# A change to a kernel

A Trainium2 kernel in raw Bass. Each change is traced through the code before it is run; then its result is given, and at the end why.

## The inputs

From the reference program:

~~~python
D_MODEL = 1024
BATCH = 1
SEQ = 512
DEPTH = 1
MEM_LEN = 256
HG_HEADS = 4
HG_KEY_DIM = 128
HG_VAL_DIM = 128
HG_KW = HG_HEADS * HG_KEY_DIM
HG_VW = HG_HEADS * HG_VAL_DIM
HG_CHUNK = 64
ATT_Q_HEADS = 8
ATT_KV_HEADS = 2
ATT_GROUP = ATT_Q_HEADS // ATT_KV_HEADS
ATT_HEAD_DIM = 64
ATT_QW = ATT_Q_HEADS * ATT_HEAD_DIM
ATT_KVW = ATT_KV_HEADS * ATT_HEAD_DIM
WINDOW = 128
ATT_BLOCK = 128
ROPE_THETA = 500000.0
ROT_DIM = ATT_HEAD_DIM // 4
MEM_HEADS = 4
MEM_HEAD_DIM = D_MODEL // MEM_HEADS
D_FF = 2816
CONV_WIDTH = 3
NORM_EPS = 1e-6
IN_SPLITS = (HG_KW, HG_KW, HG_KW, HG_VW, HG_VW, ATT_QW, ATT_KVW, ATT_KVW, D_MODEL, D_MODEL)
IN_COLS = sum(IN_SPLITS)
SPLIT_IDX = [int(c) for c in np.cumsum(IN_SPLITS)[:-1]]
DEPTH_2 = 2
N_EVEN = (DEPTH_2 + 1) // 2
N_ODD = DEPTH_2 // 2
POOL_WINDOWS = (2, 4, 8, 16)
POOL_GROUPS = len(POOL_WINDOWS)
POOL_DIM = D_MODEL // 2
POOL_GROUP_DIM = POOL_DIM // POOL_GROUPS
MLA_HEADS = 8
QK_NOPE_DIM = D_MODEL // 16
Q_BLOCK = 128
def setup_inputs(seed=0):
    out = dict(first_inputs(seed))
    for name, value in second_inputs(seed + 1).items():
        if name != "x":
            out[name + "_2"] = value
    return out
def setup_inputs(seed=0):
    import zlib
    import numpy as np
    out = dict(_drawn_inputs(seed))
    spreads = {}
    factors = {'norm_mix': 3.517,
     'hg_norm': 5.359,
     'attn_sink': 64.0,
     'norm_mem': 8.0,
     'norm_mem_kv': 8.0,
     'norm_ffn': 2.682,
     'conv_b': 7.71,
     'a_q_a_norm_2': 8.0,
     'a_kv_a_norm_2': 5.766,
     'a_q_head_norm_2': 8.0,
     'a_k_head_norm_2': 8.0,
     'ffn2_norm_2': 7.688,
     'a_pool_scale_2': 7.448}
    for name, (base, spread) in spreads.items():
        noise = np.random.default_rng([zlib.crc32(name.encode()), seed]).standard_normal(out[name].shape)
        drawn = base * np.exp(spread * noise) if base else spread * noise
        out[name] = __import__('jax').numpy.asarray(drawn.astype(out[name].dtype))
    for name, factor in factors.items():
        out[name] = (out[name] * factor).astype(out[name].dtype)
    return out
~~~

## The kernel

This version passes the check below. Parts that the changes do not touch are left out, as marked.

~~~python
from contextlib import ExitStack
import numpy as np
import concourse.bass as bass
from concourse import mybir
F32 = mybir.dt.float32
F32R = mybir.dt.float32r
U8 = mybir.dt.uint8
I32 = mybir.dt.int32
ALU = mybir.AluOpType
ACT = mybir.ActivationFunctionType
AX = mybir.AxisListType
P = 128
S = 512
# ... lines 14 to 18 left out
HEADS = 4
HK = 128
BLK = S // P
WIN_HEADS, WIN_KV, WIN_D = 8, 2, 64
WIN_TILES = WIN_HEADS // 2
# ... lines 24 to 69 left out
def row(tensor, i):
    if isinstance(i, int):
        return tensor[:, i, :]
    return tensor[:, bass.ds(i, 1), :].rearrange("p a n -> p (a n)")
# ... lines 74 to 79 left out
def build(nc, stream, x_in, mem_in, pos_in, par_in, const_in, out):
    ctx = ExitStack()
    with ctx:
# ... lines 83 to 87 left out
            return at[0] - nbytes
        def place(name, offset, shape, dt=F32):
            return nc.alloc_sbuf_tensor_at(name, shape, dt, offset=offset)
        H_AT, XH_AT, XL_AT = take(KT * TILE), take(KT * TILE), take(KT * TILE)
        W_AT = [take(4 * CW) for _ in range(6)]
        HID = take(2 * FT * TILE)
        TMP = take(2 * 4 * (S + 8) + 2 * TILE)
        def hid(tile):
            return HID + TILE * tile
        h = place("h", H_AT, [P, KT, S])
        x_hi = place("x_hi", XH_AT, [P, KT, S], F32R)
        x_lo = place("x_lo", XL_AT, [P, KT, S], F32R)
        stage = [place(f"stage{i}", W_AT[i], [P, CW]) for i in range(2)]
        w_hi = [place(f"w_hi{i}", W_AT[2 + i], [P, CW], F32R) for i in range(2)]
        w_lo = [place(f"w_lo{i}", W_AT[4 + i], [P, CW], F32R) for i in range(2)]
        gate_b = place("gate_b", TMP, [P, 2, S + 8])
        up_b = place("up_b", TMP + 2 * 4 * (S + 8), [P, 2, S])
        rstd = place("rstd", take(TILE), [P, S])
        ssum = place("ssum", take(TILE), [P, S])
        sq = place("sq", take(TILE), [P, S])
        par = place("par", take(4 * NPAR), [P, NPAR])
        const2 = place("const2", take(4 * 2 * P), [P, 2 * P])
        ident, ones = const2[:, 0:P], const2[:, P:2 * P]
        small = place("small", take(4 * 64), [P, 64])
        ls_mask = place("ls_mask", take(7 * P), [P, 7, P], U8)
        ROPE = take(2 * TILE)
        rope_c = place("rope_c", ROPE, [P, S])
        rope_s = place("rope_s", ROPE + TILE, [P, S])
        assert at[0] <= 229344
        f_hi = place("f_hi", HID, [P, FT, S], F32R)
        f_lo = place("f_lo", hid(FT), [P, FT, S], F32R)
        qf = place("qf", hid(0), [P, 12, S])
        v_nat = place("v_nat", hid(12), [P, BLK, HEADS * HK])
        g_silu = place("g_silu", hid(16), [P, HEADS, S])
        late = place("late", hid(4), [P, 4, S])
        late_att = place("late_att", hid(8), [P, 4, S])
        rec_hi = place("rec_hi", hid(26), [P, HEADS, S], F32R)
        rec_lo = place("rec_lo", hid(30), [P, HEADS, S], F32R)
        att_hi = place("att_hi", hid(34), [P, WIN_TILES, S], F32R)
        att_lo = place("att_lo", hid(38), [P, WIN_TILES, S], F32R)
        mrg_hi = place("mrg_hi", hid(12), [P, KT, S], F32R)
        mrg_lo = place("mrg_lo", hid(0), [P, KT, S], F32R)
        QQ = [place(f"QQ{e}", hid(20 if e == 0 else 34), [P, 2, S]) for e in range(2)]
        KK = [place(f"KK{e}", hid(22 if e == 0 else 36), [P, 2, S]) for e in range(2)]
        TA = [place(f"TA{e}", hid(24 if e == 0 else 38), [P, 2, S // 2]) for e in range(2)]
        TB = [place(f"TB{e}", hid(25 if e == 0 else 39), [P, 2, S // 4]) for e in range(2)]
        KC = [sq, ssum]
        A = [place(f"A{e}", hid(40) if e == 0 else TMP, [P, BLK, S]) for e in range(2)]
        qa = place("qa", hid(0), [P, WIN_TILES, S])
        k_f = place("k_f", TMP, [P, S])
        w_s = [place(f"w_s{e}", XH_AT + 3 * e * TILE, [P, 3, S]) for e in range(2)]
        w_pT = [place(f"w_pT{e}", XH_AT + (6 + 3 * e) * TILE, [P, 3, S]) for e in range(2)]
        w_o = [place(f"w_o{e}", TMP + (1 + e) * TILE, [P, BLK, P]) for e in range(2)]
        rot_t = place("rot_t", hid(23), [P, S])
        v_f, va = place("v_f", hid(24), [P, S]), place("va", hid(14), [P, BLK, P])
        band = place("band", hid(12), [P, 384])
        wa_const_r = place("wa_const_r", hid(15), [P, 6 * P], F32R)
        band_r, eye_r = wa_const_r[:, 0:640], wa_const_r[:, 640:768]
        k_z = [place(f"k_z{p}", hid(17 + p), [P, S]) for p in range(2)]
        pos_i = place("pos_i", hid(34), [P, S], I32)
        ang = place("ang", hid(35), [P, S])
        turns = place("turns", hid(36), [P, S])
        mask_f = place("mask_f", hid(38), [P, 7, P])
        sq8 = place("sq8", hid(0), [P, KT, S])
        r_diag = place("r_diag", hid(42), [P, BLK, P])
        sq_b = place("sq_b", ROPE, [P, 2, S])
        both_sum = up_b[:, 0, :]
        r_col = small[:, 48:52]
        mem_raw = place("mem_raw", XH_AT + 12 * TILE, [P, KT, MEM])
        mem_hi = place("mem_hi", hid(20), [P, KT, MEM], F32R)
        mem_lo2 = [place("mem_lo0", hid(24), [P, KT // 2, MEM], F32R), place("mem_lo1", hid(42), [P, KT // 2, MEM], F32R)]
        mem_r, mem_t = rope_c[:, 0:MEM], rope_s[:, :].rearrange("p (a n) -> p a n", a=2)
        def mem_lo(k):
            return mem_lo2[k // 4][:, k % 4]
        km_hi = place("km_hi", hid(0), [P, KT, MEM], F32R)
        km_lo = place("km_lo", hid(4), [P, KT, MEM], F32R)
        vm_hi = place("vm_hi", hid(8), [P, 2, D], F32R)
        vm_lo = place("vm_lo", hid(12), [P, 2, D], F32R)
        qm = place("qm", ROPE, [P, 2, S])
        qm_hi = [place(f"qm_hi{e}", hid(24 - 8 * e), [P, 2, S], F32R) for e in range(2)]
        qm_lo = [place(f"qm_lo{e}", hid(26 - 8 * e), [P, 2, S], F32R) for e in range(2)]
        m_p = [place(f"m_p{e}", hid(20 + 2 * e), [P, BLK, MEM]) for e in range(2)]
        pm_hi = place("pm_hi", TMP, [P, 2, S], F32R)
        pm_lo = place("pm_lo", TMP + 2 * TILE, [P, 2, S], F32R)
        mo_hi = place("mo_hi", hid(28), [P, KT, S], F32R)
        mo_lo = place("mo_lo", hid(36), [P, KT, S], F32R)
        PAD = 8
        u_p = place("u_p", hid(0), [P, 4, PAD + S])
        lat = place("lat", hid(5), [P, 6, S])
        lat_hi = place("lat_hi", hid(11), [P, 5, S], F32R)
        lat_lo = place("lat_lo", hid(16), [P, 5, S], F32R)
        lat_q2 = place("lat_q2", hid(21), [P, 5, S])
        lat_r = place("lat_r", hid(29), [P, 2, S])
        pl_hi = place("pl_hi", hid(21), [P, 4, S], F32R)
        pl_lo = place("pl_lo", hid(25), [P, 4, S], F32R)
        win = place("win", hid(36), [P, 7, PAD + S])
        cnt = place("cnt", TMP, [P, 4, 16])
        v_mla = place("v_mla", hid(29), [P, BLK, MLA_HEADS * MLA_V])
        t5 = place("t5", hid(31), [P, S])
        pc2 = place("pc2", hid(33), [P, 2 * P + 224])
        causal, twice, sel = pc2[:, 0:P], pc2[:, P:2 * P], pc2[:, 2 * P:2 * P + 224]
        rope = place("rope", ROPE, [P, S])
        ident_r, causal_r = place("ident_r", ROPE + TILE, [P, P], F32R), place("causal_r", ROPE + TILE + 4 * P, [P, P], F32R)
        cat_hi = [place("cat_hi0", hid(36), [P, 4, S], F32R), place("cat_hi1", hid(20), [P, 4, S], F32R)]
        cat_lo = [place("cat_lo0", hid(40), [P, 4, S], F32R), place("cat_lo1", hid(25), [P, 4, S], F32R)]
        q_h = place("q_h", XH_AT, [P, MLA_HEADS, S])
        k_h = place("k_h", XL_AT, [P, MLA_HEADS, S])
        hd_q = [place(f"hd_q{e}", hid(tile), [P, S]) for e, tile in enumerate((34, 35, 8, 9))]
        hd_r, rq = sq, rstd[:, 0:4 * MLA_HEADS]
# ... lines 197 to 228 left out
        ls_o, ls_sq, ls_ss, ls_std, ls_norm, ls_hi, rec_ready = (sem("ls_o"), sem("ls_sq"), sem("ls_ss"), sem("ls_std"),
                                                                 sem("ls_norm"), sem("ls_hi"), sem("rec_ready"))
        const_landed, wa_const_ready, kv_done, rot_step = (
            sem("const_landed"), sem("wa_const_ready"), sem("kv_done"), sem("rot_step"))
# ... lines 233 to 240 left out
            sem("mem_landed"), sem("mem_sq_ready"), sem("mem_stat"), sem("mem_std"), sem("mem_n"), sem("mem_hi_ready"), sem("mem_ready"))
        mem_kv, qm_hi_ready, qm_ready, pm_hi_ready = (
            sem("mem_kv"), sem("qm_hi_ready"), sem("qm_ready"), sem("pm_hi_ready"))
        ma_scores, ma_max, ma_exp, ma_den, ma_p, ma_turned, ma_pT, ma_o, ma_hi, mo_ready = (
            sem("ma_scores"), sem("ma_max"), sem("ma_exp"), sem("ma_den"), sem("ma_p"), sem("ma_turned"), sem("ma_pT"),
            sem("ma_o"), sem("ma_hi"), sem("mo_ready"))
        rope2_landed, lat_sq, lat_stat, lat_std, lat_recip, lat_n, lat_hi_ready, lat_ready = (
            sem("rope2_landed"), sem("lat_sq"), sem("lat_stat"), sem("lat_std"), sem("lat_recip"), sem("lat_n"), sem("lat_hi_ready"), sem("lat_ready"))
        pool_scaled = sem("pool_scaled")
        u_pad, pool_step, pl_hi_ready, pl_ready, mla_tile, cat0_hi, cat0_ready = (
            sem("u_pad"), sem("pool_step"), sem("pl_hi_ready"), sem("pl_ready"), sem("mla_tile"), sem("cat0_hi"), sem("cat0_ready"))
        mla_const, t5_ready, kr_sum, kr_copied = sem("mla_const"), sem("t5_ready"), sem("kr_sum"), sem("kr_copied")
        hd_sq, hd_stat, hd_std, hd_rstd = sem("hd_sq"), sem("hd_stat"), sem("hd_std"), sem("hd_rstd")
        rq_turned = sem("rq_turned")
        hd_rhi_ready, hd_rsplit, la_spread, la_norm = sem("hd_rhi_ready"), sem("hd_rsplit"), sem("la_spread"), sem("la_norm")
        la_scores, la_max, la_exp, la_den, la_turned, la_pT, la_pT_act, la_o, la_ot, la_back, la_hi, cat1_ready = (
            sem("la_scores"), sem("la_max"), sem("la_exp"), sem("la_den"), sem("la_turned"), sem("la_pT"), sem("la_pT_act"),
            sem("la_o"), sem("la_ot"), sem("la_back"), sem("la_hi"), sem("cat1_ready"))
        cu_pad, cu_ready, cv_step, cz_ready, cc_hi_ready, cc_ready = (
            sem("cu_pad"), sem("cu_ready"), sem("cv_step"), sem("cz_ready"), sem("cc_hi_ready"), sem("cc_ready"))
        out_done = sem("out_done")
        def pc(name, i, n=1):
            k = COL[name] + i
            return par[:, k:k + n] if isinstance(k, int) else par[:, bass.ds(k, n)]
        def cc(name, n):
            return const_in[:, CCOL[name]:CCOL[name] + n]
        UPS = {f"up{i}": i for i in range(5)}
        FOLLOWED = {
            "mix_out": "norm_mem", "mem_o": "norm_ffn", "down0": "both", "down1": "mix_0",
            "a_out": "ffn2_0", "down2": "ffn1_1", "down3": "mix_1", "c_out": "ffn2_1", "down4": None}
        SCALE = {"mix_out": 1.0, "mem_o": 1.0, "down0": 1.0, "down1": 0.5, "a_out": 1.0, "down2": 0.5, "down3": 0.5,
                 "c_out": 1.0, "down4": 0.5}
        XR0, _n = {}, 0
        for name in RESIDUALS:
            XR0[name] = KT + _n
            _n += KT if FOLLOWED[name] else 0
        STATS = ["mix_out", "mem_o", "down0", "renorm", "down1", "a_out", "down2", "down3", "c_out"]
        NS0 = {name: 1 + i for i, name in enumerate(STATS)}
        MLA_LAST = [7, 12, 19]
        def mla_done(engine, i):
            if i in MLA_LAST:
                engine.wait_ge(chunk_done, C0["mla"] + MLA_LAST.index(i) + 1)
            else:
                engine.wait_ge(mla_tile, i + 1 - sum(m < i for m in MLA_LAST))
        SCORE_BANKS = [[3], [2, 0], [1]]
        KEY_SQUARE = [0, 2, 3, 1]
        SPREAD_AT = {2: [0, 1], 3: [2, 3], 4: [4], 5: [5], 6: [6], 7: [7]}
        CAUSAL_AT = {4: (0, 0), 3: (1, 0), 1: (1, 3 * P), 2: (2, 0)}
        TURNED_AT = {0: (2, 0), 1: (0, 0), 2: (1, 0), 3: (2, 2 * P)}
        TURNED_OF = {b: range(max(b - 1, 0), min(b + 2, BLK)) for b in range(BLK)}
        WINDOW_BANKS = [[2, 3, 4], [0, 1, 5]]
# ... lines 292 to 298 stand in the diff
            if j < 2:
                return h[:, 4 * j:4 * j + 2, :], h[:, 4 * j + 2:4 * j + 4, :]
            return late[:, 2 * j - 4:2 * j - 2, :], late_att[:, 2 * j - 4:2 * j - 2, :]
        def gate_home(it, i):
            return gates(2 * it + i // 2)[i % 2]
        def ls_level(it, level, e):
            w = 1 << (level - 1)
            odd, even = (TA[e], S // 2), (TB[e], S // 4)
            new, old = (odd, even) if level % 2 else (even, odd)
            base, pitch = (rows(qf, it * 4 + (2 * e + 4), 2), S) if w == 1 else (old[0][:, :, :], old[1])
            return w, S // (2 * w), base, pitch, new
        def walk(engine, n, body, first=0):
            with engine.Fori(first, n) as it:
                body(it)
        block = ctx.enter_context(nc.Block())
        @block.sync
        def _(sp):
            def load(c, slot):
                src = stream[c] if isinstance(c, int) else stream[bass.ds(c, 1)].rearrange("a p n -> p (a n)")
                sp.dma_start(stage[slot][:, :], src).then_inc(landed[slot], 16)
            for i in range(4):
                at = slice(i * S, (i + 1) * S)
                sp.dma_start(h[:, 2 * i:2 * i + 2, :], x_in[:, 2 * i:2 * i + 2, :]).then_inc(x_landed[i], 16)
                sp.dma_start(stage[0][:, at], stream[0][:, at]).then_inc(x_landed[i], 16)
            load(1, 1)
            def two(i):
                for s in range(2):
                    sp.wait_ge(lo_ready, i * 2 + s - 1)
                    load(i * 2 + s, s)
            walk(sp, CHUNKS // 2, two, 1)
            if CHUNKS % 2:
                sp.wait_ge(lo_ready, CHUNKS - 2)
                load(CHUNKS - 1, (CHUNKS - 1) % 2)
            for m in range(KT):
                sp.wait_ge(acc_evac, T0["down4"] + m + 1)
                sp.dma_start(out[:, m, :], h[:, m, :]).then_inc(out_done, 16)
            sp.wait_ge(out_done, 16 * KT)
        @block.scalar
        def _(act):
            def split_hi(c):
                n, reg = c
                if isinstance(reg, int) and n + reg >= CHUNKS:
                    return
                slot = n % 2
                act.wait_ge(landed[slot], reg * 8 + 16 * (n // 2 + slot))
                if n >= 2:
                    act.wait_ge(chunk_done, reg + (n - 1))
                act.activation(w_hi[slot][:, :], stage[slot][:, :], ACT.Copy).then_inc(hi_ready, 1)
            def stat(n, bias_scale=1.0 / D):
                act.wait_ge(stat_done, n + 1)
                act.activation(ssum[:, :], ps[:, 4, :], ACT.Sqrt, bias=pc("eps", 0), scale=bias_scale).then_inc(std_ready, 1)
            def residual(name):
# ... lines 351 to 353 left out
                def step(it):
                    for pair in range(2):
                        for k in range(per // 2):
                            split_hi((c0 + 2 + pair * (per // 2) + k, it * per))
                        for e in range(2):
                            m = 2 * pair + e
                            if gain:
                                act.wait_ge(acc_evac, it * 4 + t0 + m + 1)
                                act.activation(row(x_hi, it * 4 + m), row(h, it * 4 + m), ACT.Copy,
                                               scale=pc(gain, it * 4 + m)).then_inc(x_hi_ready, 1)
                            if name == "down0":
                                act.wait_ge(both_ss, past(it * 4 + m))
                                act.activation(sq_b[:, e, :], row(h, it * 4 + m), ACT.Square,
# ... lines 367 to 372 left out
            def up(name):
                c0, t0, f0, conv = C0[name], T0[name], FT * UPS[name], name == "up0"
                def step(it):
# ... lines 376 to 384 left out
                    for e in range(2):
                        act.wait_ge(prod_ready, it * 2 + f0 + e + 1)
                        act.activation(row(f_hi, it * 2 + e), up_b[:, e, :], ACT.Copy).then_inc(f_hi_ready, 1)
# ... lines 388 to 426 left out
            def ls_tail(it):
# ... lines 428 to 473 left out
                for e in range(2):
                    act.wait_ge(ls_norm, it * 8 + 4 * e + 4)
                    act.activation(row(rec_hi, it * 2 + e), TA[e][:, :, :].rearrange("p a n -> p (a n)"), ACT.Copy).then_inc(ls_hi, 1)
# ... lines 477 to 499 left out
            act.wait_ge(rot_step, 3 * (ROTATED.index("k") + 1))
            act.activation(k_z[1][:, :], k_f[:, :], ACT.Copy, scale=pc("kv_half", 1)).then_inc(k_padded, 1)
# ... lines 502 to 504 left out
            for v in range(WIN_HEADS):
# ... lines 506 to 508 left out
                if v == 0:
                    act.wait_ge(va_turned, 1)
                    act.activation(va[:, :, :], ps[:, 6, :].rearrange("p (a n) -> p a n", a=BLK), ACT.Copy).then_inc(va_ready, 1)
# ... lines 512 to 700 left out
            def conv_mix(it):
                for j in range(2):
                    for k in range(3):
                        split_hi((c0 + 2 + 3 * j + k, it * 6))
                    for e in range(2):
                        act.wait_ge(cz_ready, it * 4 + 2 * j + e + 1)
                        act.activation(row(cc_hi, it * 4 + 2 * j + e), cv[:, e, :], ACT.Copy).then_inc(cc_hi_ready, 1)
# ... lines 708 to 713 left out
        def _(dve):
            for at_start in (rec_ready, mo_ready, mrg_ready, f_ready):
                dve.sem_inc(at_start, 1)
            def split_lo(c):
# ... lines 718 to 722 left out
                dve.tensor_tensor(w_lo[slot][:, :], stage[slot][:, :], w_hi[slot][:, :].bitcast(F32),
                                  ALU.subtract).then_inc(lo_ready, 1)
# ... lines 725 to 728 left out
            def residual(name):
# ... lines 730 to 732 left out
                def step(it):
                    for pair in range(2):
# ... lines 735 to 739 left out
                        for e in range(2):
                            m = 2 * pair + e
                            hm = row(h, it * 4 + m)
# ... lines 743 to 746 left out
                        for e in range(2):
                            m = 2 * pair + e
                            if gain:
                                dve.wait_ge(x_hi_ready, it * 4 + (r0 + m + 1))
                                dve.scalar_tensor_tensor(row(x_lo, it * 4 + m), row(h, it * 4 + m), pc(gain, it * 4 + m),
                                                         row(x_hi, it * 4 + m).bitcast(F32), ALU.mult, ALU.subtract).then_inc(x_ready, 1)
# ... lines 753 to 757 left out
            def up(name):
                c0, t0, f0, conv = C0[name], T0[name], FT * UPS[name], name == "up0"
                def step(it):
# ... lines 761 to 781 left out
                    for e in range(2):
                        dve.wait_ge(f_hi_ready, it * 2 + (f0 + e + 1))
                        dve.tensor_tensor(row(f_lo, it * 2 + e), up_b[:, e, :], row(f_hi, it * 2 + e).bitcast(F32), ALU.subtract).then_inc(f_ready, 1)
                walk(dve, FT // 2, step)
            def first_piece(c, i):
                at = slice(i * S, (i + 1) * S)
                dve.wait_ge(hi_ready if i == 3 else first_hi, c + 1 if i == 3 else 3 * c + i + 1)
                dve.tensor_tensor(w_lo[c][:, at], stage[c][:, at], w_hi[c][:, at].bitcast(F32),
                                  ALU.subtract).then_inc(lo_ready if i == 3 else first_lo, 1)
            dve.wait_ge(par_landed, 32)
            for i in range(4):
                for k in range(2 * i, 2 * i + 2):
                    dve.wait_ge(x_hi_ready, k + 1)
                    dve.scalar_tensor_tensor(x_lo[:, k, :], h[:, k, :], pc("norm_mix", k), x_hi[:, k, :].bitcast(F32),
                                             ALU.mult, ALU.subtract).then_inc(x_ready, 1)
# ... lines 797 to 814 left out
            link(dve.tensor_tensor(lb, a0, t8, ALU.subtract), lb_step)
            dve.tensor_tensor(om, a1, t8, ALU.subtract).then_inc(lb_step, 1)
# ... lines 817 to 826 left out
            dve.wait_ge(lb_exp, 2)
            link(dve.tensor_tensor(t8, lb, om, ALU.add), lb_step)
            link(dve.reciprocal(t8, t8), lb_step)
            link(dve.tensor_tensor(lb, lb, t8, ALU.mult), lb_step)
            link(dve.tensor_scalar(om, lb, -1.0, 1.0, ALU.mult, ALU.add), lb_step)
            def qf_step(it):
                for j in range(2):
                    dve.wait_ge(chunk_done, it * 2 + (c0 + j + 1))
                    for e in range(2):
                        dve.tensor_tensor(row(qf, it * 4 + 2 * j + e), ps[:, (t0 + 2 * j + e) % 4, :], rstd[:, :], ALU.mult).then_inc(acc_evac, 1)
                    split_lo((c0 + j + 2, it * 2))
            walk(dve, 3, qf_step, 1)
            dve.tensor_tensor(r_diag[:, :, :], rstd[:, :].rearrange("p (a n) -> p a n", a=BLK), free(ident, 0, [[0, BLK], [1, P]]),
                              ALU.mult).then_inc(r_col_step, 1)
            dve.wait_ge(r_col_step, 1)
            dve.tensor_reduce(r_col, r_diag[:, :, :], AX.X, ALU.add).then_inc(r_col_step, 1)
            two_pi = 2.0 * np.pi
            p1 = 6.28125
            p2 = float(np.float32(np.round((two_pi - p1) * 2.0 ** 22) / 2.0 ** 22))
            p3 = float(np.float32(two_pi - p1 - p2))
            big = 1.5 * 2.0 ** 23
            top = 3.1415925
            dve.wait_ge(mask_landed, 16)
            link(dve.tensor_copy(ls_mask[:, :, :], mask_f[:, :, :]), lb_step)
            dve.wait_ge(pos_landed, 16)
            link(dve.tensor_copy(ang[:, :], pos_i[:, :]), lb_step)
            link(dve.tensor_scalar(ang[:, :], ang[:, :], pc("inv_freq", 0), None, ALU.mult), lb_step)
            link(dve.tensor_scalar(turns[:, :], ang[:, :], 1.0 / two_pi, None, ALU.mult), lb_step)
            link(dve.tensor_scalar(turns[:, :], turns[:, :], big, None, ALU.add), lb_step)
            link(dve.tensor_scalar(turns[:, :], turns[:, :], -big, None, ALU.add), lb_step)
            for part in (p1, p2, p3):
                link(dve.scalar_tensor_tensor(ang[:, :], turns[:, :], -part, ang[:, :], ALU.mult, ALU.add), lb_step)
            link(dve.tensor_scalar(turns[:, :], ang[:, :], float(np.pi / 2), -two_pi, ALU.is_gt, ALU.mult), lb_step)
            link(dve.scalar_tensor_tensor(turns[:, :], ang[:, :], float(np.pi / 2), turns[:, :], ALU.add, ALU.add), lb_step)
            dve.tensor_scalar(ang[:, :], ang[:, :], top, -top, ALU.min, ALU.max).then_inc(trig, 1)
            dve.tensor_scalar(turns[:, :], turns[:, :], top, -top, ALU.min, ALU.max).then_inc(trig, 1)
            dve.wait_ge(r_col_step, 2)
            for j in range(2):
                dve.wait_ge(chunk_done, C0["v"] + j + 1)
                for b in range(BLK):
                    ins = dve.tensor_scalar(v_nat[:, b, j * PAIR:(j + 1) * PAIR],
                                            ps[:, (T0["v"] + 2 * j + b // 2) % 4, (b % 2) * PAIR:(b % 2 + 1) * PAIR],
                                            r_col[:, b:b + 1], HK ** -0.5, ALU.mult, ALU.mult)
                    if b % 2:
                        ins.then_inc(acc_evac, 1)
                split_lo((C0["v"] + j + 2, 0))
                if j == 0:
                    dve.wait_ge(qf_act, 2)
                    for i in range(8):
                        dve.tensor_scalar(qf[:, 4 + i, :], qf[:, 4 + i, :], om[:, i:i + 1], lb[:, i:i + 1], ALU.mult, ALU.add).then_inc(f_ready1, 1)
            dve.wait_ge(rope1_ready, 2)
            dve.tensor_scalar(rope_s[:, :], rope_s[:, :], pc("rot_sign", 0), None, ALU.mult).then_inc(rope1_ready, 1)
            dve.wait_ge(f_ready1, 8)
            def recurrent_lo(it):
                for e in range(2):
                    dve.wait_ge(ls_hi, it * 2 + e + 1)
                    dve.tensor_tensor(row(rec_lo, it * 2 + e), TA[e][:, :, :].rearrange("p a n -> p (a n)"),
                                      row(rec_hi, it * 2 + e).bitcast(F32), ALU.subtract).then_inc(rec_ready, 1)
            def ls_heads(it):
                def init(e):
                    f = 2 * e + 4
                    dve.wait_ge(ls_o, past(it * 2))
                    fb, ff = row(qf, it * 4 + f), row(qf, it * 4 + f + 1)
                    q = row(qf, it * 2 + e)
                    dve.tensor_tensor(QQ[e][:, 0, :], q, fb, ALU.mult)
                    dve.tensor_tensor(QQ[e][:, 1, :], q, ff, ALU.mult)
                    dve.tensor_scalar(KK[e][:, 1, :], ff, -1.0, 1.0, ALU.mult, ALU.add).then_inc(ls_init, 1)
                    dve.tensor_scalar(KK[e][:, 0, :], fb, -1.0, 1.0, ALU.mult, ALU.add).then_inc(ls_init, 1)
                    dve.wait_ge(ls_init, it * 4 + 2 * e + 2)
                    dve.tensor_tensor(A[e][:, 3, :], KK[e][:, 0, :], KK[e][:, 1, :], ALU.add).then_inc(ls_ops, 1)
                def update(level, e):
                    w, nb, base, pitch, (new, npitch) = ls_level(it, level, e)
                    k4 = free(KK[e][:, :, :], w, [[2 * w, nb], [S - w, 2], [1, w]])
                    tk = free(base, 0, [[2, nb], [pitch + 1, 2], [0, w]])
                    dve.wait_ge(ls_scores, it * 2 * LEVELS + (2 * level + e + 1))
                    dve.wait_ge(ls_diag, it * 16 + (min(2 * (level - 1), 14) + e + 1))
                    ins = dve.tensor_tensor(k4, k4, tk, ALU.mult)
                    if w < S // 4:
                        a = free(base, 0, [[pitch, 2], [2, nb]])
                        b = free(base, 1, [[pitch, 2], [2, nb]])
                        ins = dve.tensor_tensor(free(new[:, :, :], 0, [[npitch, 2], [1, nb]]), a, b, ALU.mult)
                    ins.then_inc(ls_ops, 1)
                for e in range(2):
                    init(e)
                c, t = C0["gla"] + 6 * it, T0["gla"] + 12 * it
                dve.wait_ge(chunk_done, c + 1)
                for e in range(2):
                    dve.tensor_tensor(row(g_silu, it * 2 + e), ps[:, (t + e) % 4, :], rstd[:, :], ALU.mult).then_inc(acc_evac, 1)
                split_lo((c + 2, 0))
                def gate_out(i):
                    dve.wait_ge(chunk_done, c + 2 + i)
                    b = (t + 2 + 2 * i) % 4
                    dve.tensor_tensor(gate_home(it, i), ps[:, b:b + 2, :], free(rstd[:, :], 0, [[0, 2], [1, S]]), ALU.mult).then_inc(acc_evac, 2)
                for level in range(9):
                    for e in range(2):
                        a_diag = free(A[e][:, :, :], 0, [[S + P, BLK], [1, P]])
                        bank = 4 + 2 * e + level % 2
                        s4 = ps[:, bank, :].rearrange("p (a n) -> p a n", a=BLK)
                        if level == 0:
                            dve.wait_ge(ls_scores, it * 2 * LEVELS + (e + 1))
                            dve.tensor_tensor(a_diag, s4, free(ident, 0, [[0, BLK], [1, P]]), ALU.mult).then_inc(ls_diag, 1)
                            continue
                        update(level, e)
                        if level < 8:
                            dve.copy_predicated(a_diag, free(ls_mask[:, level - 1, :], 0, [[0, BLK], [1, P]]), s4).then_inc(ls_diag, 1)
                        if level % 2 == 0 and e == 0:
                            gate_out(level // 2 - 1)
                    if level and level % 2 == 0:
                        split_lo((c + 2 + level // 2, 0))
                for e in range(2):
                    o = TA[e][:, :, :].rearrange("p a n -> p (a n)")
                    r = KK[e][:, 1, :]
                    dve.wait_ge(ls_std, it * 2 + e + 1)
                    dve.reciprocal(r, r).then_inc(ls_norm, 1)
                    dve.wait_ge(ls_norm, it * 8 + 4 * e + 1)
                    dve.tensor_tensor(o, ps[:, 5 + 2 * e, :], r, ALU.mult).then_inc(ls_norm, 1)
                    dve.wait_ge(ls_norm, it * 8 + 4 * e + 2)
                    dve.tensor_scalar(o, o, pc("hg_norm", it * 2 + e), None, ALU.mult).then_inc(ls_norm, 1)
                    dve.wait_ge(ls_norm, it * 8 + 4 * e + 3)
                    dve.wait_ge(g_ready, it + 1)
                    dve.tensor_tensor(o, o, row(g_silu, it * 2 + e), ALU.mult).then_inc(ls_norm, 1)
                dve.wait_ge(chunk_done, c + 6)
                for e in range(2):
                    dve.tensor_tensor(row(qa, it * 2 + e), ps[:, (t + 10 + e) % 4, :], rstd[:, :], ALU.mult).then_inc(acc_evac, 1)
                if it == 0:
                    split_lo((c + 7, 0))
                    recurrent_lo(it)
            ls_heads(0)
            ls_heads(1)
            def partners(i, target):
                dve.wait_ge(rope1_ready, 3)
                if i:
                    dve.wait_ge(rot_step, 3 * i)
                for low, high in ((0, WIN_D), (WIN_D, 0)):
                    ins = dve.tensor_tensor(rot_t[low:low + WIN_D, :], target[high:high + WIN_D, :], rope_s[high:high + WIN_D, :], ALU.mult)
                ins.then_inc(rot_step, 1)
            def turned_by(i, target):
                dve.wait_ge(rot_step, 3 * i + 1)
                dve.tensor_tensor(target, target, rope_c[:, :], ALU.mult).then_inc(rot_step, 1)
                dve.wait_ge(rot_step, 3 * i + 2)
                dve.tensor_tensor(target, target, rot_t[:, :], ALU.add).then_inc(rot_step, 1)
            def rotate(i, target):
                partners(i, target)
                turned_by(i, target)
            def maxima(v):
                j, p = v // 2, v % 2
                mx, nm = small[:, 56 + 4 * p:60 + 4 * p], small[:, 4 * p:4 * p + 4]
                for bank, blocks in enumerate(WINDOW_ORDER):
                    dve.wait_ge(wa_scores, 3 * v + bank + 1)
                    for n in blocks:
                        b, c = WINDOW_AT[n]
                        w = len(WINDOW_OF[n]) * P
                        ins = dve.tensor_reduce(mx[:, n:n + 1], ps[:, WINDOW_BANKS[p][b], c:c + w], AX.X, ALU.max)
                ins.then_inc(wa_max, 1)
                dve.wait_ge(wa_max, 2 * v + 1)
                dve.tensor_scalar(nm, mx, pc("sink", j + 4 * p), -1.0, ALU.max, ALU.mult).then_inc(wa_max, 1)
            def denominators(v):
                p = v % 2
                d, es, rd = small[:, 8 + 4 * p:12 + 4 * p], small[:, 16 + 4 * p:20 + 4 * p], small[:, 24 + 4 * p:28 + 4 * p]
                dve.wait_ge(wa_exp, v + 1)
                if v >= 2:
                    dve.wait_ge(wa_ot, v - 1)
                dve.tensor_tensor(rd, d, es, ALU.add).then_inc(wa_den, 1)
                dve.wait_ge(wa_den, 2 * v + 1)
                dve.reciprocal(rd, rd).then_inc(wa_den, 1)
            def turned(v):
                p = v % 2
                b0 = WINDOW_BANKS[p][0]
                dve.wait_ge(wa_turned, v + 1)
                dve.tensor_copy(w_pT[p][:, 0:2, 0:384], ps[:, b0:b0 + 2, 0:384]).then_inc(wa_pT, 1)
            def out_divided(v):
                j, p = v // 2, v % 2
                half = slice(WIN_D * p, WIN_D * (p + 1))
                dve.wait_ge(wa_o, v + 1)
                dve.wait_ge(wa_den, 2 * v + 2)
                dve.tensor_tensor(w_o[j % 2][:, :, half], ps[:, 6, :].rearrange("p (a n) -> p a n", a=BLK)[:, :, half],
                                  free(small[:, 24 + 4 * p:28 + 4 * p], 0, [[1, BLK], [0, WIN_D]]), ALU.mult).then_inc(wa_ot, 1)
            def out_lo(j):
                dve.wait_ge(wa_hi, j + 1)
# ... lines 1006 to 1020 stand in the diff
            for v in range(WIN_HEADS):
                denominators(v)
                turned(v)
                if v:
                    out_divided(v - 1)
# ... lines 1026 to 1031 stand in the diff
                if v in (0, 2):
                    partners(3 + v // 2, qa[:, 2 + v // 2, :])
                if v in (1, 3):
                    turned_by(3 + v // 2, qa[:, 2 + v // 2, :])
                if v >= 3 and v % 2:
                    out_lo(v // 2 - 1)
            out_divided(WIN_HEADS - 1)
            out_lo(3)
            def mem_normed(k):
                if k >= 2:
                    dve.wait_ge(mem_ready, k - 1)
                dve.scalar_tensor_tensor(mem_t[:, k % 2, :], mem_raw[:, k, :], pc("norm_mem_kv", k), mem_r, ALU.mult, ALU.mult).then_inc(mem_n, 1)
            def mem_rest(k):
                dve.wait_ge(mem_hi_ready, k + 1)
                dve.tensor_tensor(mem_lo(k), mem_t[:, k % 2, :], mem_hi[:, k, :].bitcast(F32), ALU.subtract).then_inc(mem_ready, 1)
            c0, t0 = C0["merge"], T0["merge"]
            for i, (j, side) in enumerate(BRANCHES):
                gate = gates(j)
                if side == 0:
                    dve.wait_ge(branch_done, j + 1)
                else:
                    dve.wait_ge(chunk_done, c0 + j + 1)
                dve.wait_ge(gate_sig, 1 if j < 2 else 2)
                for e in range(2):
                    dve.tensor_tensor(gate[side][:, e, :], gate[side][:, e, :], ps[:, (t0 + 2 * i + e) % 4, :], ALU.mult).then_inc(acc_evac, 1)
                if side == 1:
                    split_lo((c0 + j + 2, 0))
                    for e in range(2):
                        dve.wait_ge(acc_evac, t0 + 2 * i + e + 1)
                        dve.tensor_tensor(gate[1][:, e, :], gate[1][:, e, :], gate[0][:, e, :], ALU.add).then_inc(mrg_sum, 1)
                    for e in range(2):
                        dve.wait_ge(mrg_hi_ready, 2 * j + e + 1)
                        dve.tensor_tensor(mrg_lo[:, 2 * j + e, :], gate[1][:, e, :], mrg_hi[:, 2 * j + e, :].bitcast(F32), ALU.subtract).then_inc(mrg_ready, 1)
            dve.wait_ge(mem_std, 1)
            dve.reciprocal(mem_r, mem_r).then_inc(mem_std, 1)
            dve.wait_ge(mem_std, 2)
            mem_normed(0)
            for k in range(KT):
                if k + 1 < KT:
                    mem_normed(k + 1)
                mem_rest(k)
            dve.wait_ge(x_back, 32)
            residual("mix_out")
            def mem_chunks(name, to, hi):
                c0, t0, n0 = C0[name], T0[name], 0 if name == "mem_k" else 4
                def step(it):
                    for j in range(2):
                        b = (t0 + 2 * j) % 4
                        i = it * 2 + j
                        dve.wait_ge(mem_kv, i + n0 + 1)
                        dve.wait_ge(chunk_done, i + (c0 + 1))
                        dve.tensor_tensor(to(i), ps[:, b:b + 2, 0:MEM], hi(i).bitcast(F32), ALU.subtract).then_inc(acc_evac, 2)
                        split_lo((c0 + j + 2, it * 2))
                walk(dve, 2, step)
            mem_chunks("mem_k", lambda i: rows(km_lo, i * 2, 2), lambda i: rows(km_hi, i * 2, 2))
            mem_chunks("mem_v", lambda i: vm_lo[:, :, bass.ds(i * PAIR, PAIR)], lambda i: vm_hi[:, :, bass.ds(i * PAIR, PAIR)])
            norm_rstd(NS0["mix_out"])
            c2, t2 = C0["mem_q"], T0["mem_q"]
# ... lines 1090 to 1095 left out
            def q_rest(u):
                dve.wait_ge(acc_evac, t2 + 2 * u + 2)
                dve.wait_ge(qm_hi_ready, u + 1)
                dve.tensor_tensor(qm_lo[u % 2][:, :, :], qm[:, :, :], qm_hi[u % 2][:, :, :].bitcast(F32), ALU.subtract).then_inc(qm_ready, 1)
# ... lines 1100 to 1116 left out
            for u in range(MEM_HEADS):
# ... lines 1118 to 1121 left out
                dve.tensor_tensor(pm_lo[:, :, :], ps[:, 6:8, :], pm_hi[:, :, :].bitcast(F32), ALU.subtract).then_inc(ma_pT, 1)
# ... lines 1123 to 1127 left out
                for d in range(2):
                    dve.tensor_tensor(mo_lo[:, 2 * u + d, :], ps[:, 6 + d, :], mo_hi[:, 2 * u + d, :].bitcast(F32),
                                      ALU.subtract).then_inc(mo_ready, 1)
# ... lines 1131 to 1166 left out
            def lat_rest(n, i):
                dve.wait_ge(lat_hi_ready, n + 1)
                dve.tensor_tensor(lat_lo[:, i, :], lat[:, i, :], lat_hi[:, i, :].bitcast(F32), ALU.subtract).then_inc(lat_ready, 1)
# ... lines 1170 to 1216 left out
            dve.tensor_tensor(hd_rlo[:, :], hd_r[:, :], hd_rhi[:, :].bitcast(F32), ALU.subtract).then_inc(hd_rsplit, 1)
# ... lines 1218 to 1220 left out
            for i in range(2, 8):
# ... lines 1222 to 1224 left out
                if i == 5:
                    for g in range(4):
                        dve.wait_ge(pl_hi_ready, g + 1)
                        dve.tensor_tensor(pl_lo[:, g, :], u_p[:, g, PAD:PAD + S], pl_hi[:, g, :].bitcast(F32), ALU.subtract).then_inc(pl_ready, 1)
# ... lines 1229 to 1266 left out
            def out_lo(pair):
                dve.wait_ge(la_hi, pair + 1)
                dve.tensor_tensor(cat_lo[1][:, pair, :], ps[:, 7, :], cat_hi[1][:, pair, :].bitcast(F32), ALU.subtract).then_inc(cat1_ready, 1)
            maxima(0)
            maxima(1)
            for v in range(MLA_HEADS):
# ... lines 1273 to 1276 left out
                if 2 <= v < 6:
                    dve.wait_ge(cat0_hi, v - 1)
                    dve.tensor_tensor(cat_lo[0][:, v - 2, :], u_p[:, v - 2, PAD:PAD + S], cat_hi[0][:, v - 2, :].bitcast(F32), ALU.subtract).then_inc(cat0_ready, 1)
# ... lines 1280 to 1311 left out
            def conv_mix(it):
                for j in range(2):
# ... lines 1314 to 1321 left out
                    for e in range(2):
                        f = it * 4 + 2 * j + e
                        dve.wait_ge(cc_hi_ready, it * 4 + 2 * j + e + 1)
                        dve.tensor_tensor(row(cc_lo, f), cv[:, e, :], row(cc_hi, f).bitcast(F32), ALU.subtract).then_inc(cc_ready, 1)
# ... lines 1326 to 1331 left out
        def _(pool):
            def sums(name):
# ... lines 1334 to 1341 left out
                def own(m):
                    pool.wait_ge(acc_evac, m + (T0[name] + 1))
                    pool.wait_ge(ss_ready, m + (base + 1))
                    pool.tensor_tensor(sq[:, :], row(h, m), row(h, m), ALU.mult).then_inc(sq_ready, 1)
# ... lines 1346 to 1370 left out
            def ls_copies(it):
                for e in range(2):
                    pool.wait_ge(ls_o, past(it * 2))
                    pool.tensor_copy(A[e][:, 2, :], row(qf, it * 2 + e)).then_inc(ls_q, 1)
# ... lines 1375 to 1431 left out
            for g in range(4):
# ... lines 1433 to 1435 left out
                pool.tensor_tensor(u, b, u, ALU.subtract).then_inc(pool_step, 1)
# ... lines 1437 to 1456 left out
        def _(pe):
# ... lines 1458 to 1626 left out
            def scores(v):
# ... lines 1628 to 1634 left out
                if v % 2 == 0:
                    pe.wait_ge(rot_step, 3 * (ROTATED.index(f"q{j}") + 1))
                for b, blocks in enumerate(WINDOW_ORDER):
# ... lines 1638 to 1640 left out
                    for n in blocks:
                        _, at = WINDOW_AT[n]
                        k0, w = WINDOW_OF[n][0] * P, len(WINDOW_OF[n]) * P
                        mm = pe.matmul(ps[:, bank, at:at + w], qa[:, j, n * P:(n + 1) * P], k_z[p][:, k0:k0 + w], start=(b < 2), stop=(n == 3))
# ... lines 1645 to 1657 left out
            def values(v):
# ... lines 1659 to 1666 left out
                for n in range(BLK):
                    for b in WINDOW_OF[n]:
                        at_bank, at = TURNED_AT[b]
                        at += (n - TURNED_OF[b][0]) * P
                        mm = pe.matmul(ps[:, 6, n * P + WIN_D * p:n * P + WIN_D * (p + 1)], w_pT[p][:, at_bank, at:at + P], va[:, b, half],
# ... lines 1672 to 1682 left out
            def branch(i, tiles=range(4)):
                j, side = BRANCHES[i]
                c, t = C0["merge"] + j, T0["merge"] + 2 * i
                hi, lo = (rec_hi, rec_lo) if side == 0 else (att_hi, att_lo)
                begin(c, t, 2)
                if i == 0:
                    pe.wait_ge(rec_ready, past(HEADS))
# ... lines 1690 to 1698 left out
            for v in range(WIN_HEADS):
                turn(v)
                if v == 0:
                    pe.wait_ge(acc_evac, T0["merge"])
                    for b in range(BLK):
                        mm = pe.transpose(ps[:, 6, b * P:(b + 1) * P], v_f[:, b * P:(b + 1) * P], ident)
# ... lines 1705 to 2006 left out
def _paired():
    p, d = np.divmod(np.arange(P), WIN_D)
    rot, rest = WIN_D // 8, WIN_D // 2 - WIN_D // 8
    row = np.where(d < 2 * rot, d // rot * WIN_D + p * rot + d % rot,
                   (d - 2 * rot) // rest * WIN_D + 2 * rot + p * rest + (d - 2 * rot) % rest)
    return np.argsort(row)
# ... lines 2013 to 2141 left out
~~~

## The check

Each version is built for the chip and then run in the instruction-level simulator with its race detector on. The run must end, and the outputs must be finite and agree with the reference within bounds. A version can fail by a data race, a semaphore race, a deadlock, NaN or inf, wrong values, a read of memory that it has not written, or a refusal by the build. The simulator fills memory that was never written with NaN and refuses most reads of bytes that still belong to an earlier tile.

## Change 1, to the kernel above

~~~diff
--- before.py
+++ after.py
@@ -292,7 +292,7 @@
         WINDOW_AT = {1: (0, 0), 2: (1, 0), 0: (2, 0), 3: (2, 2 * P)}
         WINDOW_OF = TURNED_OF
         WINDOW_ORDER = [[1], [2], [0, 3]]
-        ROTATED = ["q0", "q1", "k", "q2", "q3"]
+        ROTATED = ["q0", "k", "q1", "q2", "q3"]
         LEVELS = 10
         BRANCHES = [(0, 0), (1, 0), (0, 1), (1, 1), (2, 0), (2, 1), (3, 0), (3, 1)]
         def gates(j):
@@ -1006,15 +1006,14 @@
                 dve.tensor_tensor(att_lo[:, j, :], ps[:, 7, :], att_hi[:, j, :].bitcast(F32), ALU.subtract).then_inc(att_ready, 1)
             t0 = T0["kv_a"]
             rotate(0, qa[:, 0, :])
-            rotate(1, qa[:, 1, :])
             dve.wait_ge(kv_done, 1)
             dve.scalar_tensor_tensor(k_f[:, :], ps[:, t0 % 4, :], WIN_D ** -0.5, rstd[:, :], ALU.mult, ALU.mult).then_inc(acc_evac, 1)
             dve.wait_ge(acc_evac, t0 + 1)
-            rotate(2, k_f[:, :])
-            dve.wait_ge(rot_step, 9)
+            rotate(1, k_f[:, :])
+            dve.wait_ge(rot_step, 6)
             dve.tensor_scalar(k_z[0][:, :], k_f[:, :], pc("kv_half", 0), None, ALU.mult).then_inc(k_padded, 1)
-            recurrent_lo(1)
             maxima(0)
+            rotate(2, qa[:, 1, :])
             maxima(1)
             dve.wait_ge(chunk_done, C0["kv_a"] + 1)
             dve.tensor_tensor(v_f[:, :], ps[:, 7, :], rstd[:, :], ALU.mult).then_inc(acc_evac, 1)
@@ -1026,6 +1025,8 @@
                 if v == 4:
                     split_lo((C0["kv_a"] + 1, 0))
                 if v == 5:
+                    recurrent_lo(1)
+                if v == 6:
                     split_lo((C0["kv_a"] + 2, 0))
                 if v + 2 < WIN_HEADS:
                     maxima(v + 2)
~~~

### Trace

1. The diff, in order.
- `ROTATED` becomes q0, k, q1, q2, q3. It sets the `rot_step` thresholds in ACT and PE.
- The block before the head loop drops `rotate(1, qa[:, 1, :])`, makes `k_f` rotation 1, waits `rot_step` 6, removes `recurrent_lo(1)`, and puts `rotate(2, qa[:, 1, :])` between `maxima(0)` and `maxima(1)`. Buffers: `qa`, `k_f`, `rot_t`, `k_z[0]`.
- In the head loop, v == 5 now runs `recurrent_lo(1)` (`TA`, `rec_hi`, `rec_lo`, `ls_hi`, `rec_ready`), and the second `split_lo` moves to v == 6.

2. Rotation counts. Each rotation adds 3: one from `partners`, two from `turned_by`. q0 gives 3. `k_f` waits 3, 4 and 5 and ends at 6. q1 waits 6, 7 and 8 and ends at 9. q2 is i = 3 and waits 9 first, ending at 12; q3 ends at 15. ACT's `3 * (ROTATED.index("k") + 1)` is 6, equal to DVE's new wait. PE's thresholds are q0 3, q1 9, q2 12, q3 15. All agree.

3. Can `maxima(0)` before q1's rotation block itself? It waits for `wa_scores` 1 to 3, from scores(0) on q0 and k. `maxima(1)` uses j = 0 as well. The first scores on q1 are v = 2, and `maxima(2)` stands inside the loop, after rotation 2. No cycle appears in the printed lines.

4. `rot_t` is one buffer at hid(23). `partners(1)` waits `rot_step` 3, raised by the add that read `rot_t` for q0. `partners(2)` waits 6, raised by the add for k. Reuse is closed by those waits.

5. The moved read: what does `recurrent_lo(1)` need? For e = 0 and 1 it waits `ls_hi` 3 and 4, then computes `rec_lo` as `TA[e]` minus `rec_hi`, rows 2 and 3. `TA[e]` is [P, 2, 256] fp32, or 2048 bytes per partition, which is one tile. `TA[0]` is at hid(24) and `TA[1]` at hid(38). Do both survive until v == 5?

6. `v_f` is placed at hid(24), [P, S], the same 2048 bytes as `TA[0]`. After `maxima(1)`, before the loop, DVE runs `dve.tensor_tensor(v_f[:, :], ps[:, 7, :], rstd[:, :], ALU.mult)`. Formerly `recurrent_lo(1)` came ahead of it. Now the read at v == 5 finds the V projection in `TA[0]`. No printed line restores it.

7. `att_lo` starts at hid(38), so `att_lo[:, 0, :]` covers `TA[1]`. The loop calls `out_lo(v // 2 - 1)` for odd v >= 3. Trips v = 0, 1, 2 write none; v = 3 writes tile 0; v = 5 reads `TA[1]` earlier in its body than its own `out_lo(1)`, but two trips too late. `TA[1]` then holds attention residuals.

8. Result: `rec_hi` rows 2 and 3 hold the rounded recurrent output. The correct `rec_lo` is a small rounding residual. Now row 2 becomes V minus `rec_hi`, and row 3 becomes a tiny number minus `rec_hi`, which about cancels that head in hi plus lo. Two of four recurrent heads enter the merge wrongly, at full size. Every byte read is written and finite.

9. Does losing the `ls_hi` wait also make a race? ACT reads `TA[0]` for `rec_hi`, and DVE writes `v_f`. ACT later computes `k_z[1]` and raises `k_padded`; the Trainium skill states that ScalarE is strict FIFO. `maxima(1)` depends on scores(1), which reads `k_z[1]`. PE's wait on `k_padded` is in left-out lines, so this chain is likely but not fully visible. For `TA[1]`, `out_lo(0)` waits `wa_hi`, raised after further attention work.

10. Does late `rec_ready` hang PE? `branch(0)` waits `rec_ready` at `past(HEADS)`. Its place among the turns is left out. It also needs merge chunk 0's low weights, split at v == 4, one trip before the new place. The later `split_lo` at v == 6 serves the next chunk. No cycle can be shown from the printed lines.

11. Weighing: the overwritten `TA[0]` and `TA[1]` are certain on every schedule, since the writes and later reads are in DVE program order. A race or a hang would rest on unseen PE lines. The forecast is finite, wrong outputs from `rec_lo` rows 2 and 3.

Verdict before the run: it gives wrong values (chance of passing: 3 in 100).

### Result

The version read memory that it had not written, or went out of bounds.

~~~text
RuntimeError: Attempt to read data for sbuf tensor TA0_86 (id: 43) accessed memory that's potentially conflicting with
  - v_f_101 (line 90, 
~~~

## Trying a fix

Step 6 found this: `TA0_86` (id 43) is `TA[0]`, read at v == 5; `v_f_101` (line 90, where the message is cut) is its overwriter. Step 7's `TA[1]` slips likewise. The repair tried here runs `recurrent_lo(1)` before both overwrites; before `maxima(1)` keeps it behind `maxima(0)`.

~~~diff
--- before.py
+++ after.py
@@ -1015,4 +1015,5 @@
             maxima(0)
             rotate(2, qa[:, 1, :])
+            recurrent_lo(1)
             maxima(1)
             dve.wait_ge(chunk_done, C0["kv_a"] + 1)
@@ -1025,6 +1026,4 @@
                 if v == 4:
                     split_lo((C0["kv_a"] + 1, 0))
-                if v == 5:
-                    recurrent_lo(1)
                 if v == 6:
                     split_lo((C0["kv_a"] + 2, 0))
~~~

Both `TA` tiles are now read before `v_f` and `att_lo` are written, with `maxima(1)` between, as in the passing version. The counts of `ls_hi`, `rec_ready` and `rot_step` keep their totals. The remaining risk is the `split_lo` kept at v == 6: PE would hang if left-out lines use that chunk before `turn(6)`. The window banks make that unlikely, since scores and turns still occupy them. A pass is likely. Chance of passing: 88 in 100.

The patched version passed the check.

The run confirms that the moved `recurrent_lo(1)` and the `split_lo` kept at v == 6 pass together; neither hunk was run alone, and the patched version was not run on a chip. The patch cures the fault. It gives up the delay of `recurrent_lo(1)` to v == 5 and puts its waits ahead of `maxima(1)`. A place after `maxima(1)`, before the `v_f` write, would also precede both overwrites in DVE's program order, but without `maxima(1)`'s own wait between the reads and the `v_f` write. The forecast on PE's order rested on left-out lines.

## Why change 1 failed

The deciding rule is the check's: most reads of bytes that hold another tile's data are refused, and this `tensor_tensor` read is one of them. The run therefore stops before any values are compared. Before the change, the call ahead of `maxima(0)` protected both reads, because it put them before either overwrite, with DVE's own waits on `wa_max` in `maxima(0)` and `maxima(1)` between.

By the code's order a chip would be harmed too: `rec_lo` row 2 would be the V projection minus `rec_hi`, with no error (not run).

The trace in hindsight. Steps 5 to 7 found the cause, including the buffer pair in the message. Step 8 went wrong: "Every byte read is written and finite" was taken to mean that the run reaches the comparison. It was never asked whether the simulator permits reading `TA[0]` through its own name once `v_f` owns the bytes. The check says that most such reads are refused, and the `place` calls of `TA[0]` and `v_f` at `hid(24)` show two separate tensors. Step 11 repeated the slip by ranking wrong values first; the check stops at the read, before values are compared.

Step 7's second overlap, `TA[1]` under `att_lo`, is real in the failing order but would be met after e = 0. The patched version lacks it, since both reads precede the head loop. The possible race in step 9 was left open and the message does not report it.

To carry over. When a read is moved later in a kernel that places several named tensors on overlapping bytes, list every write through another name that it now passes. If one overlaps and is ordered before the read, and the bytes are not written again through the read tensor's own name before the read, forecast, for most reads, the refused read under this check before wrong values.
